# A change to a kernel

A Trainium2 kernel in raw Bass. Each change is traced through the code before it is run; then its result is given, and at the end why.

## The inputs

From the reference program:

~~~python
D_MODEL = 1024
BATCH = 1
SEQ = 1024
DEPTH = 1
DEC_BATCH = 8
DEC_SEQ = 8
PAST_LEN = 8192
PAGE_SIZE = 128
POOL_WINDOWS = (2, 4, 8, 16)
POOL_GROUPS = len(POOL_WINDOWS)
POOL_GROUP_DIM = D_MODEL // 8
POOL_WIDTH = POOL_GROUPS * POOL_GROUP_DIM
POOL_HIST = max(POOL_WINDOWS) - 1
ML_HEADS = 4
ML_WIDTH = D_MODEL
ML_HEAD_DIM = ML_WIDTH // ML_HEADS
ML_CHUNK = 64
M_INIT = -1e30
D_FF = ((8 * D_MODEL + 3 * 256 - 1) // (3 * 256)) * 256
EPS = 1e-6
IN_WIDTHS = (POOL_WIDTH, ML_WIDTH, ML_WIDTH, ML_WIDTH, ML_WIDTH, ML_HEADS, ML_HEADS, D_MODEL, D_MODEL)
N_IN = sum(IN_WIDTHS)
IN_SPLITS = tuple(sum(IN_WIDTHS[:i + 1]) for i in range(len(IN_WIDTHS) - 1))
kernel_name = "hybrid_pool_mlstm_adaln_decode_step"
_drawn_inputs = setup_inputs
def setup_inputs(seed: int = 0) -> dict:
    key = jax.random.key(seed)
    ks = jax.random.split(key, 32)
    nrm = lambda i, shape, s=1.0: jax.random.normal(ks[i], shape, jnp.float32) * s
    D, H, DK = D_MODEL, ML_HEADS, ML_HEAD_DIM
    return {
        "x_prompt": nrm(0, (BATCH, SEQ, D)),
        "x_sample": nrm(1, (DEC_BATCH, DEC_SEQ, D)),
        "c_prompt": nrm(2, (BATCH, D)),
        "c_sample": nrm(3, (DEC_BATCH, D)),
        "state_pool": nrm(4, (DEPTH, DEC_BATCH, POOL_HIST, POOL_WIDTH)),
        "state_mlstm_c": nrm(5, (DEPTH, DEC_BATCH, H, DK, DK), 0.5),
        "state_mlstm_n": nrm(6, (DEPTH, DEC_BATCH, H, DK), 0.5),
        "state_mlstm_m": nrm(7, (DEPTH, DEC_BATCH, H)),
        "g_mix": 1.0 + nrm(8, (DEPTH, D), 0.02),
        "g_ffn": 1.0 + nrm(9, (DEPTH, D), 0.02),
        "g_final": 1.0 + nrm(10, (D,), 0.02),
        "w_ada": nrm(11, (DEPTH, D, 6 * D), 0.5 * D ** -0.5),
        "b_ada": nrm(12, (DEPTH, 6 * D), 0.02),
        "w_in": nrm(13, (DEPTH, D, N_IN), D ** -0.5),
        "b_igate": nrm(14, (DEPTH, H), 0.1),
        "b_fgate": jnp.linspace(3.0, 6.0, H, dtype=jnp.float32)[None, :] + nrm(15, (DEPTH, H), 0.1),
        "w_pool": nrm(16, (DEPTH, POOL_GROUPS, POOL_GROUP_DIM, POOL_GROUP_DIM), POOL_GROUP_DIM ** -0.5),
        "s_pool": 0.5 + nrm(17, (DEPTH, POOL_WIDTH), 0.1),
        "g_head": 1.0 + nrm(18, (DEPTH, ML_WIDTH), 0.02),
        "w_branch_pool": nrm(19, (DEPTH, POOL_WIDTH, D), POOL_WIDTH ** -0.5),
        "w_branch_mlstm": nrm(20, (DEPTH, ML_WIDTH, D), ML_WIDTH ** -0.5),
        "w_out": nrm(21, (DEPTH, D, D), D ** -0.5),
        "w_gate_up": nrm(22, (DEPTH, D, 2 * D_FF), D ** -0.5),
        "w_down": nrm(23, (DEPTH, D_FF, D), D_FF ** -0.5),
    }
def setup_inputs(seed=0):
    import zlib
    import numpy as np
    out = dict(_drawn_inputs(seed))
    spreads = {}
    factors = {'g_ffn': 8.0, 'g_final': 8.604, 's_pool': 3.757, 'g_head': 27.84}
    for name, (base, spread) in spreads.items():
        noise = np.random.default_rng([zlib.crc32(name.encode()), seed]).standard_normal(out[name].shape)
        drawn = base * np.exp(spread * noise) if base else spread * noise
        out[name] = __import__('jax').numpy.asarray(drawn.astype(out[name].dtype))
    for name, factor in factors.items():
        out[name] = (out[name] * factor).astype(out[name].dtype)
    return out
~~~

## The kernel

This version passes the check below. Parts that the changes do not touch are left out, as marked.

~~~python
from contextlib import ExitStack
import concourse.bass as bass
from concourse import mybir
F32 = mybir.dt.float32
F32R = mybir.dt.float32r
ALU = mybir.AluOpType
ACT = mybir.ActivationFunctionType
ds = bass.ds
P = 128
D = 1024
KT = D // P
SEQ = 1024
NB, NT = 8, 8
SMP = NB * NT
T = SEQ + SMP
TT = 9
CH = ((0, 384), (384, 768), (768, T))
GRP = 1 + NB
PW = 512
PG = PW // P
HIST = 15
H = 4
# ... lines 23 to 33 left out
NA = 6 * KT
V_MIX, V_FFN, V_FIN, V_HEAD, V_POOL, V_ADA = 0, 8, 16, 24, 32, 36
NV = V_ADA + NA
SH1, SC1, GT1, SH2, SC2, GT2 = (KT * j for j in range(6))
Z_U, Z_Q, Z_K, Z_V, Z_O, Z_GP, Z_GM, Z_X, Z_D = 0, 4, 12, 20, 28, 36, 44, 52, 60
GATE_COL = PW + 4 * D
# ... lines 40 to 48 stand in the diff
R_COLS = R_L1 + 14
R_L2 = R_L1 + 32
RPC = 23
R_UT = R_L2 + NCK * RPC
# ... lines 53 to 59 stand in the diff
    if n < U_BM:
        return T_BP + 2 * (n - U_BP) + 1
# ... lines 62 to 68 left out
def trunk(nc, x_prompt, x_sample, c_prompt, c_sample, state_pool, state_c, state_n, state_m,
# ... lines 70 to 75 left out
    negg_dram = nc.dram_tensor("negg_rows", (HC, CK), F32).ap()
    tab_s_dram = nc.dram_tensor("tab_s", (5, HC, NT), F32).ap()
    decay_dram = nc.dram_tensor("decay_rows", (2, HC), F32).ap()
    top = ExitStack()
    with top:
        top.enter_context(nc.allow_non_contiguous_dma(reason="single columns of gates, stabilisers and normalisers"))
        def sem(name):
            return top.enter_context(nc.semaphore(name))
        def sb(stack, name, shape, dt=F32):
            return stack.enter_context(nc.sbuf_tensor(name, shape, dt))
        ident = sb(top, "ident", [P, P])
        ones = sb(top, "ones", [P, P])
        vec = sb(top, "vec", [P, NV])
        mod = sb(top, "mod", [P, NA, GRP])
        amp1 = sb(top, "amp1", [P, KT, GRP])
        amp2 = sb(top, "amp2", [P, KT, GRP])
        epsc = sb(top, "epsc", [P, 1])
# ... lines 93 to 96 left out
        act_lo = sb(top, "act_lo", [P, KT, T], F32R)
        stage = sb(top, "stage", [P, 2, T])
        dec = sb(top, "dec", [P, 2, HC])
        colp = sb(top, "colp", [P, 4, HC])
        scol = sb(top, "scol", [SMP, 4, H])
# ... lines 102 to 113 stand in the diff
        hrow = sb(early, "hrow", [NB * HIST, PW])
# ... lines 115 to 120 stand in the diff
        win = sb(mixer, "win", [P, 2, HIST + SEQ])
        mixer.close()
        gtab = ExitStack()
        sb(gtab, "over_xtok", [P, TT * D])
        gates = sb(gtab, "gates", [8, T])
# ... lines 126 to 134 left out
        hmT = sb(top, "hmT", [P, KT, T])
# ... lines 136 to 177 left out
        sq = sb(top, "sq", [P, T])
        ssq = sb(top, "ssq", [P, T])
# ... lines 180 to 184 left out
        dT = sb(brn, "dT", [P, 2, T])
        brn.close()
        ffn = ExitStack()
        a_hi = sb(ffn, "a_hi", [P, 2, T], F32R)
        a_lo = sb(ffn, "a_lo", [P, 2, T], F32R)
# ... lines 190 to 196 stand in the diff
        misc = top.enter_context(nc.psum_tensor("misc", [P, 2, 512], F32))
# ... lines 198 to 213 stand in the diff
        lnterm_ready, cummax_ready, mprow_ready = sem("lnterm_ready"), sem("cummax_ready"), sem("mprow_ready")
        g_ready, gexp_ready, tables_ready = sem("g_ready"), sem("gexp_ready"), sem("tables_ready")
        tables_out, tables_in = sem("tables_out"), sem("tables_in")
        ext_in, d_out = sem("ext_in"), sem("d_out")
        qkv_in, mls_init, chunk_prep = pair("qkv_in"), sem("mls_init"), sem("chunk_prep")
        weights_exp, inter_ready = sem("weights_exp"), sem("inter_ready")
        msq_ready, hstd_ready, hf_ready = sem("msq_ready"), sem("hstd_ready"), sem("hf_ready")
        outs = sem("outs")
        head_in, cs_out = pair("head_in"), pair("cs_out")
        vs_init, head_prep, head_keys, head_kb = sem("vs_init"), sem("head_prep"), sem("head_keys"), sem("head_kb")
        pe_passed, pool_passed = sem("pe_passed"), sem("pool_passed")
        n_ready, nO_ready = sem("n_ready"), sem("nO_ready")
        d_in = pair("d_in")
        yphi_ready = sem("yphi_ready")
        gin_in, oin_in = pair("gin_in"), pair("oin_in")
# ... lines 229 to 239 stand in the diff
            return k % 2, k // 2 + i * (per // 2)
        def wait_full(eng, sems, k, i=0, per=0, inc=1):
            slot, n = turn(k, i, per)
            eng.wait_ge(sems[slot], n * inc + inc)
# ... lines 244 to 247 left out
        def tile(k, c, lo=0, hi=None):
            return dense[:, 3 * (k % 2) + c, lo:CH[c][1] - CH[c][0] if hi is None else hi]
        def tile_wide(k):
            return dense[:, 3 * (k % 2):3 * (k % 2) + 2, 0:384]
        def wide(ap):
            return ap[:, 0:768].rearrange("p (c t) -> p c t", c=2)
        def bank(r, n=512, rows=P):
            return misc[0:rows, r % 2, 0:n]
# ... lines 256 to 258 left out
            return ap.unsqueeze(2).to_broadcast([P, NB, NT])
        def row(ap3, k):
# ... lines 261 to 266 stand in the diff
            def w_cols(w, col, n=P):
                return w[:, ds(col, n)].rearrange("(k p) n -> p k n", p=P)
            def load(n, src, i=0, per=0, kt=KT):
                wait_free(sp, raw_free, n, i, per)
                sp.dma_start(raw[:, n % 2, :].rearrange("p (k n) -> p k n", k=kt), src).then_inc(raw_in[n % 2], 16)
            def ada_load(a, i=0, per=0):
                wait_free(sp, ada_free, a, i, per)
                sp.dma_start(ada_w[:, a % 2, :, :], w_cols(w_ada[0], i * (256 * per) + 256 * a, 256)
# ... lines 275 to 293 stand in the diff
            sp.wait_ge(gates_out, 32)
            for n, h0 in (("ig", 0), ("fg", H)):
                sp.dma_start(tab[n][:, 0:CK], gate_rows_p[h0:h0 + H].rearrange("h (c t) -> (h c) t", t=CK)
                             ).then_inc(gates_in, 16)
                sp.dma_start(tab[n][:, CK:GL], gate_rows_s[h0:h0 + H].rearrange("h (c t) -> (h c) t", t=NT)
                             ).then_inc(gates_in, 16)
# ... lines 300 to 308 stand in the diff
            for j, n in enumerate(("r", "winter", "emt", "wend16", "negg")):
                sp.dma_start(tab_s_dram[j], tab[n][:, CK:GL]).then_inc(tables_out, 16)
            for j, col in enumerate((CK - 1, GL - 1)):
                sp.dma_start(decay_dram[j].rearrange("(r o) -> r o", o=1), tab["winter"][:, col:col + 1]
# ... lines 313 to 319 left out
            sp.dma_start(negg_s[:, :, :].rearrange("p h t -> p (h t)"),
                         tab_s_dram[4].rearrange("r t -> (r t)").partition_broadcast(SMP)).then_inc(tables_in, 16)
            for q in range(4):
                for h in range(H):
                    sp.dma_start(scol[:, q, h:h + 1],
# ... lines 325 to 332 stand in the diff
                col = PW + 3 * D + g * D + (2 * H if g else 0) + P * (j % 2)
                load(U_L2 + j, w_cols(w_in[0], i * 256 + col), i, per)
            def chunk_load(c, ci):
                sp.dma_start(qkv[:, c, :, :], z[Z_Q:Z_O, :, ds(ci * CK, CK)].rearrange("j p t -> p j t")
                             ).then_inc(qkv_in[c], 16)
                src = negg_dram.rearrange("(h c) t -> c h t", h=H)[ds(ci, 1)].rearrange("o h t -> (o h) t")
                sp.dma_start(neggb[:, c, :, :], src.partition_broadcast(P)).then_inc(qkv_in[c], 16)
            for j in range(2):
                l2_load(j)
            sp.wait_ge(x_spilled, 16)
# ... lines 343 to 446 left out
            for tt in range(TT):
                sp.wait_ge(ytok_act, tt + 1)
                sp.wait_ge(ytok_dve, tt + 1)
                dst = y_prompt[0, tt * P:(tt + 1) * P] if tt < 8 else y_sample.rearrange("b t d -> (b t) d")
# ... lines 451 to 454 left out
        def _(pool):
            step = [0]
            def link(ins):
                step[0] += 1
                ins.then_inc(pool_step, 1)
                pool.wait_ge(pool_step, step[0])
            pool.memset(ones[:, :], 1.0).then_inc(consts_ready, 1)
            pool.memset(epsc[:, :], EPS).then_inc(consts_ready, 1)
# ... lines 463 to 468 stand in the diff
            for g in range(PG):
# ... lines 470 to 473 left out
            for s in range(2):
                pool.wait_ge(stage_out[s], 2 * 16)
            for g in range(PG):
                pool.dma_start(ext_p[:, g, HIST:HIST + SEQ], z[Z_U + g, :, 0:SEQ]).then_inc(ext_in, 16)
                pool.dma_start(ext_s[:, g, :, HIST:HIST + NT], smp3(z[Z_U + g, :, SEQ:T])).then_inc(ext_in, 16)
            pool.wait_ge(ext_in, 2 * PG * 16)
            wait_full(pool, round_free, R_COLS + 1)
            for g in range(PG):
                for smp_part in (False, True):
# ... lines 483 to 488 left out
                    src, span, turn_ = ext, 1, 0
                    while span < 2 << g:
                        dst, turn_ = bufs[turn_], 1 - turn_
                        link(pool.tensor_tensor(cut(dst, 2 * span - 1, n), cut(src, 2 * span - 1, n),
                                                cut(src, span - 1, n - span), ALU.add))
                        src, span = dst, 2 * span
                    dst = bufs[turn_]
# ... lines 496 to 540 left out
            with pool.Fori(0, H // 2) as i:
                for s in range(2):
# ... lines 543 to 549 left out
                    pool.sem_inc(pool_passed, 1)
# ... lines 551 to 557 left out
                    pool.sem_inc(pool_passed, 1)
# ... lines 559 to 564 stand in the diff
                kw_ = {} if bias is None else {"bias": bias}
                act.activation(wide(dst), tile_wide(k), func, scale=scale, **kw_)
                return act.activation(dst[:, 768:T], tile(k, 2), func, scale=scale, **kw_)
            def split_hi(n, i=0, per=0):
                wait_full(act, raw_in, n, i, per, inc=16)
                act.activation(w_hi[:, n % 2, :], raw[:, n % 2, :], ACT.Copy).then_inc(hi_ready, 1)
            def modulation(r, m, a=None, i=0, per=0, mdyn=None):
                wait_full(act, round_full, r, i, per)
                if a is not None:
                    act.sem_inc(ada_free[a % 2], 1)
                if mdyn is None:
                    out, b = mod[:, m, :], vec[:, V_ADA + m:V_ADA + m + 1]
# ... lines 577 to 614 stand in the diff
            act.activation(wide(gates[:, :]), dense[0:8, s:s + 2, 0:384], ACT.Identity, bias=gbias[:, 0:1]
                           ).then_inc(gates_ready, 1)
            act.activation(gates[:, 768:T], dense[0:8, s + 2, 0:320], ACT.Identity, bias=gbias[:, 0:1]
                           ).then_inc(gates_ready, 1)
            act.wait_ge(gates_ready, 2)
            act.sem_inc(tile_free[T_GATE % 2], 1)
            split_hi(2)
            def evac(k, part, i=0, per=0):
                if part == 0:
                    wait_full(act, tile_full, k, i, per)
# ... lines 625 to 677 left out
            def chunk_act(c, i, slot):
# ... lines 679 to 685 left out
                if slot in (0, 1):
                    r = rb + 1 + slot
                    wait_full(act, round_full, r, i, 2 * RPC)
                    for a in range(2):
                        h = 2 * slot + a
                        ins = act.activation(kw[:, h, :], bank(r)[:, HD * a:HD * a + HD], ACT.Copy,
                                             scale=cur[:, c, 3, h:h + 1])
# ... lines 693 to 757 left out
            with act.Fori(0, 4) as i:
                for j in range(2):
                    k = T_BM + j
                    wait_full(act, gin_in, 8 + j, i, 2, 16)
                    act.activation(stage[:, k % 2, :], stage[:, k % 2, :], ACT.Sigmoid).then_inc(gsig_ready, 1)
                    wait_full(act, tile_full, k, i, 2)
                    split_hi(U_BM + 2 + j, i, 2)
            for k in range(KT):
                act.wait_ge(m32_ready, k + 1)
                act.activation(act_hi[:, k, :], hmT[:, k, :], ACT.Copy).then_inc(mhi_ready, 1)
            with act.Fori(0, 4) as i:
# ... lines 769 to 776 stand in the diff
            def silu(k, f, i, per=12):
                wait_full(act, tile_full, k, i, per)
                act.wait_ge(a32_ready, i * 2 + (f + 1))
                copy2(k, sil[:, :], ACT.Silu).then_inc(sil_ready, 1)
            def ffn_act(i, last=False):
# ... lines 782 to 796 left out
                for j in (4, 5):
                    wait_full(act, tile_full, last_tile(n + j), i, 12)
# ... lines 799 to 804 left out
            for k in range(KT):
                act.wait_ge(x2_ready, KT * (FI - 1) + k + 1)
# ... lines 807 to 816 stand in the diff
                wait_full(act, tile_full, k)
                if tt >= 2:
                    act.wait_ge(y_out[tt % 2], 16 * (tt // 2))
                act.activation(ytok[0:rows, tt % 2, 0:512], dense[0:rows, 3 * (k % 2), :], ACT.Copy,
                               scale=rcol[0:rows, tt:tt + 1]).then_inc(ytok_act, 1)
        @block.vector
        def _(dve):
# ... lines 824 to 826 left out
            def link(ins):
                steps[0] += 1
                ins.then_inc(dve_step, 1)
                dve.wait_ge(dve_step, now())
# ... lines 831 to 847 left out
            def low_rows(k, src, hi_sem, out_sem):
                dve.wait_ge(hi_sem, k + 1)
                dve.tensor_tensor(act_lo[:, k, :], src, act_hi[:, k, :].bitcast(F32), ALU.subtract).then_inc(out_sem, 1)
# ... lines 851 to 881 stand in the diff
            low_rows(KT - 1, h32[:, (KT - 1) % 2, :], hhi_ready, h_ready)
# ... lines 883 to 906 left out
            for h in range(H):
                c = slice(h * NCK, (h + 1) * NCK)
                link(dve.tensor_tensor_scan(mnext[:, c], rows2[:, 1, c], rows2[:, 0, c], NEG, ALU.max, ALU.add))
            dve.tensor_copy(mprow[:, :].rearrange("p (h c) -> p h c", h=H)[:, :, 1:NCK],
                            mnext[:, :].rearrange("p (h c) -> p h c", h=H)[:, :, 0:NCK - 1]).then_inc(mprow_ready, 1)
# ... lines 912 to 918 stand in the diff
            link(dve.tensor_scalar(tab["negg"][:, :], tab["g"][:, :], -1.0, None, ALU.mult))
            for a, cols in enumerate(parts):
                link(dve.tensor_copy(ngend[:, a:a + 1], tab["negg"][:, cols.stop - 1:cols.stop]))
            dve.tensor_tensor(tab["mt"][:, :], tab["b"][:, :], tab["g"][:, :], ALU.add).then_inc(g_ready, 1)
# ... lines 923 to 925 left out
            wait_full(dve, round_full, R_COLS)
# ... lines 927 to 1082 left out
            with dve.Fori(0, 4) as i:
                enter(i, 6)
                for j in range(2):
# ... lines 1086 to 1096 left out
                    dve.tensor_tensor(x1[:, SEQ:T], gsm[:, 0, :], xin[:, SEQ:T], ALU.add).then_inc(tile_free[k % 2], 1)
                    wait_full(dve, tile_free, k, i, 2)
                    link(dve.tensor_tensor(sq[:, :], x1, x1, ALU.mult))
                    link(dve.tensor_tensor(ssq[:, :], ssq[:, :], sq[:, :], ALU.add))
                    split_lo(U_OUT + 2 + j, i, 2)
                leave(4, 6)
            dve.sem_inc(xsum_ready, 1)
# ... lines 1104 to 1116 stand in the diff
            low_rows(KT - 1, h32[:, (KT - 1) % 2, :], h2hi_ready, h2_ready)
            dve.wait_ge(h2_ready, KT)
            def silu_taken(k, m):
                dve.wait_ge(sil_ready, m)
                dve.sem_inc(tile_free[k % 2], 1)
            def ffn_dve(i, last=False):
# ... lines 1123 to 1140 left out
                for o in range(KT):
# ... lines 1142 to 1150 left out
                    dve.tensor_tensor(smp3(g), smp3(tile(t, 2, 256, 320)), per_batch(gt[:, 1:GRP]), ALU.mult
                                      ).then_inc(tile_free[t % 2], 1)
                    wait_full(dve, tile_free, t, i, 12)
                    dve.tensor_tensor(x1[:, SEQ:T], g, x1[:, SEQ:T], ALU.add).then_inc(x2_ready, 1)
                    if o % 4 == 3 and not last:
                        split_lo(n + 6 + o // 4, i, 6)
            silu_taken(T_FFN, 1)
            split_lo(U_FFN + 2)
# ... lines 1159 to 1178 stand in the diff
                if tt >= 2:
                    dve.wait_ge(y_out[tt % 2], 16 * (tt // 2))
                dve.tensor_scalar(ytok[0:rows, tt % 2, 512:1024], dense[0:rows, 3 * (k % 2) + 1, :],
                                  rcol[0:rows, tt:tt + 1], None, ALU.mult).then_inc(ytok_dve, 1)
        @block.tensor
        def _(pe):
# ... lines 1185 to 1196 left out
            def take(r, i=0, per=0):
                wait_free(pe, round_free, r, i, per)
            def give(ins, r):
                ins.then_inc(round_full[r % 2], 1)
# ... lines 1201 to 1207 left out
            def two_units(n, k, ready):
                for j in range(2):
                    halves(n + j)
                    free_tile(k + j)
                for kk in range(KT):
# ... lines 1213 to 1228 stand in the diff
                for j in range(TT):
                    rows = P if j < 8 else SMP
                    c = j // 3
                    ins = pe.transpose(tile(k, c, P * (j - 3 * c), P * (j - 3 * c) + rows),
                                       xtok[0:rows, j, P * k:P * k + P], ident[0:rows, 0:rows])
                ins.then_inc(tile_full[k % 2], 1)
            def sum_partitions(k, src):
                free_tile(k)
# ... lines 1237 to 1244 stand in the diff
                take(r, i, per)
                for kk in range(KT):
# ... lines 1247 to 1256 stand in the diff
                rb = R_SEG[part]
                def body(i, per):
# ... lines 1259 to 1285 left out
            rows = NB * HIST
# ... lines 1287 to 1416 left out
            with pe.Fori(1, 4) as i:
# ... lines 1418 to 1424 stand in the diff
                for j in range(1 if first else 0, ups):
                    unit(n + j, k + j, i, 6, tper=12)
                wait_full(pe, tile_free, k + 2, i, 12)
# ... lines 1428 to 1436 left out
            with pe.Fori(1, FI - 1) as i:
# ... lines 1438 to 1449 stand in the diff
                if tt < 2:
                    free_tile(k)
                else:
                    pe.wait_ge(ytok_act, tt - 1)
                    pe.wait_ge(ytok_dve, tt - 1)
# ... lines 1455 to 1457 left out
                ins.then_inc(tile_full[k % 2], 1)
# ... lines 1459 to 1475 left out
    for i, shape in enumerate(_OUTS):
# ... lines 1477 to 1480 left out
~~~

## The check

Each version is built for the chip and then run in the instruction-level simulator with its race detector on. The run must end, and the outputs must be finite and agree with the reference within bounds. A version can fail by a data race, a semaphore race, a deadlock, NaN or inf, wrong values, a read of memory that it has not written, or a refusal by the build. The simulator fills memory that was never written with NaN and refuses most reads of bytes that still belong to an earlier tile. The race detector takes semaphore waits and drains, with what follows from them, as order. Queue order serves between TensorE's matmuls and transposes, except in the row-tile case below; on another engine it does not order a compute instruction's write after an earlier compute instruction's read, whatever the distance. It also counts as data races, when nothing orders them, two engines on one PSUM bank and 32-partition quadrant, reads included; two matmuls from different row tiles of one tiling mode into one bank and quadrant; and two Pool instructions in which different Q7 cores both read or both write the same 16 partitions, the cores being counted from each operand's start partition. A wait on an engine's compute instruction covers its earlier compute instructions. Most reads of SBUF or PSUM bytes last written under another tensor's name are refused, padding included.

## Change 1, to the kernel above

~~~diff
--- before.py
+++ after.py
@@ -40,9 +40,11 @@
 U_L1, U_L2, U_BP, U_BM, U_OUT, U_FFN = 1, 29, 53, 57, 65, 73
 T_SS, T_GATE, T_L1, T_L2, T_YP, T_BP, T_BM, T_OUT, T_N2, T_FFN = 8, 9, 10, 38, 62, 66, 74, 82, 90, 91
 T_Y = T_FFN + 6 * FT
-R_VEC, R_CT, R_ADA = 0, 1, 2
+R_CT, R_VEC, R_ADA = 0, 1, 2
 ADA0 = 20
-R_L1 = R_ADA + ADA0
+A_NORM = KT
+R_SS = R_ADA + 2 * (A_NORM - 1)
+R_L1 = R_ADA + ADA0 + 1
 L1_CUTS = ((0, 2), (2, 4), (4, 6), (6, 14))
 R_SEG = (R_L1, R_L1, R_L1 + 2, R_L1 + 4)
 R_GATES = R_L1 + 8
@@ -53,7 +55,11 @@
 R_SMP = R_UT + 2
 RPH = 21
 R_NOUT = R_SMP + H * RPH
-R_Y = R_NOUT + 1
+R_N2 = R_NOUT + 1
+R_Y = R_N2 + 1
+def ada_rounds(a):
+    r = R_ADA + 2 * a + (a >= A_NORM - 1)
+    return r, r + 1
 def last_tile(n):
     if n < U_BP:
         return n + T_GATE
@@ -102,12 +108,13 @@
         negg_s = sb(top, "negg_s", [SMP, H, SMP])
         gbias = sb(top, "gbias", [8, 1])
         mprev = sb(top, "mprev", [HC, 2])
+        rcol = sb(top, "rcol", [P, TT])
         early = ExitStack()
         xtok = sb(early, "xtok", [P, TT, D])
         xn = xtok[:, :, :].rearrange("p j d -> p (j d)")[:, 0:KT * T].rearrange("p (k t) -> p k t", t=T)
         xT = sb(early, "xT", [P, KT, T])
         ada_w = sb(early, "ada_w", [P, 2, KT, 256])
-        xsq = sb(early, "xsq", [P, T])
+        xsq = sb(early, "xsq", [P, 2, T])
         xssq = sb(early, "xssq", [P, T])
         cT = sb(early, "cT", [P, KT, GRP])
         vrow = sb(early, "vrow", [NV, P])
@@ -115,6 +122,7 @@
         early.close()
         h32 = stage
         cc, csig = stage[0:GRP, 0, 0:D], stage[0:GRP, 1, 0:D]
+        mod_rows = negg_s[0:GRP, :, :].rearrange("p h t -> p (h t)")
         mixer = ExitStack()
         ext_p = sb(mixer, "ext_p", [P, PG, HIST + SEQ])
         ext_s = sb(mixer, "ext_s", [P, PG, NB, HIST + NT])
@@ -190,7 +198,6 @@
         a32 = sb(ffn, "a32", [P, 2, T])
         sil = sb(ffn, "sil", [P, T])
         gsm = sb(ffn, "gsm", [P, 2, SMP])
-        rcol = sb(ffn, "rcol", [P, TT])
         ytok = sb(ffn, "ytok", [P, 2, D])
         ffn.close()
         dense = top.enter_context(nc.psum_tensor("dense", [P, 6, 512], F32))
@@ -198,16 +205,18 @@
         def pair(name):
             return [sem(name + "0"), sem(name + "1")]
         consts_ready = sem("consts_ready")
+        c_in = sem("c_in")
         small_in, nrow_in, ulast_in, wpool_in = sem("small_in"), sem("nrow_in"), sem("ulast_in"), sem("wpool_in")
         x_in = [sem(f"x_in{j}") for j in range(3)]
         raw_in, raw_free = pair("raw_in"), pair("raw_free")
         ada_in, ada_free = pair("ada_in"), pair("ada_free")
-        hi_ready, lo_ready = sem("hi_ready"), sem("lo_ready")
+        hi_ready = sem("hi_ready")
         tile_full, tile_free = pair("tile_full"), pair("tile_free")
         round_full, round_free = pair("round_full"), pair("round_free")
-        stage_full, stage_out = sem("stage_full"), pair("stage_out")
+        stage_out = pair("stage_out")
         csig_ready, silu_ready = sem("csig_ready"), sem("silu_ready")
-        ssq_ready, std_ready, x_spilled = sem("ssq_ready"), sem("std_ready"), sem("x_spilled")
+        xsq_ready, ssq_ready, xn_ready = sem("xsq_ready"), sem("ssq_ready"), sem("xn_ready")
+        std_ready, diag_ready, x_spilled = sem("std_ready"), sem("diag_ready"), sem("x_spilled")
         h32_ready, hhi_ready, h_ready = sem("h32_ready"), sem("hhi_ready"), sem("h_ready")
         dve_step, act_step, pool_step = sem("dve_step"), sem("act_step"), sem("pool_step")
         gates_ready, gates_out, gates_in = sem("gates_ready"), sem("gates_out"), sem("gates_in")
@@ -229,11 +238,11 @@
         gsig_ready, osig_ready = sem("gsig_ready"), sem("osig_ready")
         yml32_ready, ymlhi_ready, yml_ready = sem("yml32_ready"), sem("ymlhi_ready"), sem("yml_ready")
         m32_ready, mhi_ready, m_ready = sem("m32_ready"), sem("mhi_ready"), sem("m_ready")
-        xsum_ready, std2_ready = sem("xsum_ready"), sem("std2_ready")
+        xsum_ready, x1n_ready = sem("xsum_ready"), sem("x1n_ready")
         h2f_ready, h2hi_ready, h2_ready = sem("h2f_ready"), sem("h2hi_ready"), sem("h2_ready")
         sil_ready, a32_ready, ahi_ready = sem("sil_ready"), sem("a32_ready"), sem("ahi_ready")
         x2_ready, x2sq_ready, x2sum_ready = sem("x2_ready"), sem("x2sq_ready"), sem("x2sum_ready")
-        rstd3_ready, rcol_ready, xg_ready = sem("rstd3_ready"), sem("rcol_ready"), sem("xg_ready")
+        rcol_ready, xg_ready = sem("rcol_ready"), sem("xg_ready")
         ytok_act, ytok_dve, y_out = sem("ytok_act"), sem("ytok_dve"), pair("y_out")
         def turn(k, i=0, per=0):
             assert per % 2 == 0
@@ -261,6 +270,9 @@
             return ap3[:, ds(k, 1), :].rearrange("p o t -> p (o t)")
         def zrow(k):
             return z[ds(k, 1)].rearrange("o p t -> (o p) t")
+        vecs = ((V_MIX, g_mix[0]), (V_FFN, g_ffn[0]), (V_FIN, g_final), (V_HEAD, g_head[0]), (V_POOL, s_pool[0]),
+                (V_ADA, b_ada[0]))
+        small = 13 * 16
         block = top.enter_context(nc.Block())
         @block.sync
         def _(sp):
@@ -275,19 +287,22 @@
                              ).then_inc(ada_in[a % 2], 16)
             xp = x_prompt[0].rearrange("(j p) d -> p j d", p=P)
             sp.dma_start(xtok[:, 0:8, 0:512], xp[:, :, 0:512]).then_inc(x_in[0], 16)
+            for r, v in vecs:
+                n = v.shape[0] // P
+                sp.dma_start(vrow[r:r + n, :], v.rearrange("(k p) -> k p", p=P)).then_inc(small_in, 16)
             sp.dma_start(xtok[0:SMP, 8, :], x_sample.rearrange("b t d -> (b t) d")).then_inc(x_in[2], 16)
+            ada_load(0)
             sp.dma_start(xtok[:, 0:8, 512:1024], xp[:, :, 512:1024]).then_inc(x_in[1], 16)
-            for a in range(ADA0 // 2):
+            for a in range(1, ADA0 // 2):
                 ada_load(a)
-                if a == 5:
-                    load(0, w_cols(w_in[0], GATE_COL))
-                if a == 7:
-                    load(1, w_cols(w_in[0], 0))
+                if a in (5, 6):
+                    load(a - 5, w_cols(w_in[0], GATE_COL if a == 5 else 0))
+            for j in range(2):
+                ada_load(ADA0 // 2 + j)
+                load(2 + j, w_cols(w_in[0], P * (1 + j)))
             for s in range(2):
                 sp.wait_ge(tile_free[s], KT // 2)
             sp.dma_start(z[Z_X:Z_X + KT].rearrange("k p t -> p k t"), xT[:, :, :]).then_inc(x_spilled, 16)
-            load(2, w_cols(w_in[0], P))
-            load(3, w_cols(w_in[0], 2 * P))
             sp.wait_ge(gates_ready, 2)
             sp.dma_start(gate_rows_p, gates[:, 0:SEQ]).then_inc(gates_out, 16)
             sp.dma_start(gate_rows_s, gates[:, SEQ:T]).then_inc(gates_out, 16)
@@ -300,9 +315,9 @@
             def l1_loads(lo, hi):
                 with sp.Fori(lo, hi) as i:
                     for j in range(2):
-                        ada_load(ADA0 // 2 + j, i, 2)
                         for n in (4 + 2 * j, 5 + 2 * j):
                             load(n, w_cols(w_in[0], i * (4 * P) + P * (n - U_L1)), i, 4)
+                        ada_load(ADA0 // 2 + 2 + j, i, 2)
             l1_loads(0, 4)
             sp.wait_ge(tables_ready, 1)
             sp.dma_start(negg_dram, tab["negg"][:, 0:CK]).then_inc(tables_out, 16)
@@ -325,8 +340,6 @@
                                  tab_s_dram[q, h * NB:(h + 1) * NB].rearrange("b (t o) -> (b t) o", o=1)
                                  ).then_inc(tables_in, 16)
             l1_loads(4, 6)
-            for a in (ADA0 // 2 + 12, ADA0 // 2 + 13):
-                ada_load(a)
             load(28, w_cols(w_in[0], 27 * P))
             def l2_load(j, i=0, per=0):
                 g = j // 2
@@ -463,6 +476,16 @@
             link(pool.memset(ident[:, :], 0.0))
             pool.affine_select(out=ident[:, :], in_=ident[:, :], compare_op=ALU.not_equal, fill=1.0,
                                base=0, pattern=[[-1, P]], channel_multiplier=1).then_inc(consts_ready, 1)
+            for k in range(KT):
+                pool.wait_ge(xsq_ready, k + 1)
+                if k == 0:
+                    pool.tensor_copy(xssq[:, :], xsq[:, 0, :]).then_inc(ssq_ready, 1)
+                else:
+                    pool.wait_ge(ssq_ready, k)
+                    pool.tensor_tensor(xssq[:, :], xssq[:, :], xsq[:, k % 2, :], ALU.add).then_inc(ssq_ready, 1)
+            wait_full(pool, tile_free, T_SS)
+            for k in range(KT):
+                pool.tensor_tensor(xn[:, k, :], xT[:, k, :], xssq[:, :], ALU.mult).then_inc(xn_ready, 1)
             pool.wait_ge(h_ready, KT)
             pool.wait_ge(x_spilled, 16)
             pool.memset(zeros[:, :], 0.0).then_inc(consts_ready, 1)
@@ -559,6 +582,20 @@
                     for b in range(NB):
                         pool.tensor_scalar(kb[:, b, :], ks[:, :], wmask[:, s, b:b + 1], None, ALU.mult
                                            ).then_inc(head_kb, 1)
+            wait_full(pool, tile_free, T_N2)
+            for k in range(KT):
+                if k >= 2:
+                    pool.wait_ge(h2f_ready, k - 1)
+                pool.tensor_tensor((sil[:, :], a32[:, 0, :])[k % 2], hmT[:, k, :], ssq[:, :], ALU.mult
+                                   ).then_inc(x1n_ready, 1)
+            for k in range(KT):
+                pool.wait_ge(x2sq_ready, k + 1)
+                s = (sq, sil)[k % 2][:, :]
+                if k == 0:
+                    pool.tensor_copy(ssq[:, :], s).then_inc(x2sum_ready, 1)
+                else:
+                    pool.wait_ge(x2sum_ready, k)
+                    pool.tensor_tensor(ssq[:, :], ssq[:, :], s, ALU.add).then_inc(x2sum_ready, 1)
         @block.scalar
         def _(act):
             def copy2(k, dst, func=ACT.Copy, scale=1.0, bias=None):
@@ -577,38 +614,61 @@
                 else:
                     out, b = mod[:, ds(mdyn, 1), :].rearrange("p o g -> p (o g)"), vec[:, ds(mdyn + V_ADA, 1)]
                 act.activation(out, bank(r, GRP), ACT.Identity, bias=b).then_inc(round_free[r % 2], 1)
-            vecs = ((V_MIX, g_mix[0]), (V_FFN, g_ffn[0]), (V_FIN, g_final), (V_HEAD, g_head[0]), (V_POOL, s_pool[0]),
-                    (V_ADA, b_ada[0]))
-            act.dma_start(cc[0:1, :], c_prompt).then_inc(small_in, 16)
-            act.dma_start(cc[1:GRP, :], c_sample).then_inc(small_in, 16)
-            for r, v in vecs:
-                n = v.shape[0] // P
-                act.dma_start(vrow[r:r + n, :], v.rearrange("(k p) -> k p", p=P)).then_inc(small_in, 16)
+            def col_std(r):
+                wait_full(act, round_full, r)
+                act.activation(rcol[:, 0:8], bank(r, 8), ACT.Sqrt, scale=1.0 / D, bias=epsc[:, 0:1]).then_inc(std_ready, 1)
+                act.activation(rcol[0:SMP, 8:9], bank(r, 9, SMP)[:, 8:9], ACT.Sqrt, scale=1.0 / D,
+                               bias=epsc[0:SMP, 0:1]).then_inc(std_ready, 1)
+                act.wait_ge(std_ready, 2 * (1 + (R_SS, R_N2, R_Y).index(r)))
+                act.sem_inc(round_free[r % 2], 1)
+            act.dma_start(cc[0:1, :], c_prompt).then_inc(c_in, 16)
+            act.dma_start(cc[1:GRP, :], c_sample).then_inc(c_in, 16)
             act.dma_start(hrow[:, :], state_pool[0].rearrange("b t c -> (b t) c")).then_inc(small_in, 16)
             act.dma_start(gbias[0:H, :], b_igate[0].rearrange("(h o) -> h o", o=1)).then_inc(small_in, 16)
             act.dma_start(gbias[H:2 * H, :], b_fgate[0].rearrange("(h o) -> h o", o=1)).then_inc(small_in, 16)
             for h in range(H):
                 act.dma_start(mprev[h * NB:(h + 1) * NB, 1:2], state_m[0, :, h:h + 1]).then_inc(small_in, 16)
-            act.wait_ge(small_in, 15 * 16)
+            act.wait_ge(c_in, 2 * 16)
             act.activation(csig, cc, ACT.Sigmoid).then_inc(csig_ready, 1)
-            for k in range(KT):
+            def squares(k):
                 wait_full(act, tile_full, k)
-                copy2(k, xT[:, k, :])
-                if k >= 1:
-                    act.wait_ge(ssq_ready, k)
-                copy2(k, xsq[:, :], ACT.Square).then_inc(tile_free[k % 2], 1)
-            act.wait_ge(ssq_ready, KT)
-            act.wait_ge(consts_ready, 3)
-            wait_full(act, tile_full, T_SS)
-            copy2(T_SS, xsq[:, :], ACT.Sqrt, 1.0 / D, epsc[:, 0:1]).then_inc(std_ready, 1)
-            wait_full(act, round_free, R_VEC)
-            for m in range(ADA0):
-                modulation(R_ADA + m, m, m // 2 if m % 2 else None)
-            split_hi(0)
-            split_hi(1)
-            for k in range(KT):
+                if k >= 2:
+                    act.wait_ge(ssq_ready, k - 1)
+                copy2(k, xsq[:, k % 2, :], ACT.Square).then_inc(xsq_ready, 1)
+            def h_high(k):
                 act.wait_ge(h32_ready, k + 1)
                 act.activation(act_hi[:, k, :], h32[:, k % 2, :], ACT.Copy).then_inc(hhi_ready, 1)
+            squares(0)
+            squares(1)
+            act.wait_ge(consts_ready, 3)
+            for a in range(ADA0 // 2):
+                r0, r1 = ada_rounds(a)
+                wait_full(act, round_full, r0)
+                act.sem_inc(ada_free[a % 2], 1)
+                if a == 0:
+                    act.wait_ge(silu_ready, 1)
+                act.activation(mod_rows, bank(r0, 256, GRP), ACT.Copy).then_inc(round_free[r0 % 2], 1)
+                if a + 2 < KT:
+                    squares(a + 2)
+                if a == 0:
+                    wait_full(act, round_free, R_VEC)
+                wait_full(act, round_full, r1)
+                for m in (2 * a, 2 * a + 1):
+                    ins = act.activation(mod[:, m, :], bank(r1, 2 * GRP)[:, GRP * (m % 2):GRP * (m % 2) + GRP],
+                                         ACT.Identity, bias=vec[:, V_ADA + m:V_ADA + m + 1])
+                ins.then_inc(round_free[r1 % 2], 1)
+                if a == A_NORM - 2:
+                    col_std(R_SS)
+                if a == A_NORM - 1:
+                    wait_full(act, tile_full, T_SS)
+                    copy2(T_SS, xssq[:, :]).then_inc(tile_free[T_SS % 2], 1)
+                    split_hi(0)
+                    split_hi(1)
+                if a == A_NORM:
+                    h_high(0)
+            for k in range(1, KT):
+                h_high(k)
+            act.wait_ge(small_in, small)
             wait_full(act, tile_full, T_GATE)
             act.wait_ge(x_spilled, 16)
             s = 3 * (T_GATE % 2)
@@ -769,8 +829,9 @@
                 for j in range(2):
                     wait_full(act, tile_full, T_OUT + j, i, 2)
                     split_hi(U_OUT + 2 + j, i, 2)
+            col_std(R_N2)
             wait_full(act, tile_full, T_N2)
-            copy2(T_N2, sq[:, :], ACT.Sqrt, 1.0 / D, epsc[:, 0:1]).then_inc(std2_ready, 1)
+            copy2(T_N2, ssq[:, :]).then_inc(tile_free[T_N2 % 2], 1)
             for k in range(KT):
                 act.wait_ge(h2f_ready, k + 1)
                 act.activation(act_hi[:, k, :], h32[:, k % 2, :], ACT.Copy).then_inc(h2hi_ready, 1)
@@ -807,10 +868,10 @@
                 if k >= 2:
                     act.wait_ge(x2sum_ready, k - 1)
                 act.activation((sq, sil)[k % 2][:, :], hmT[:, k, :], ACT.Square).then_inc(x2sq_ready, 1)
-            wait_full(act, round_full, R_Y)
-            act.activation(rcol[:, 0:8], bank(R_Y, 8), ACT.Sqrt, scale=1.0 / D, bias=epsc[:, 0:1]).then_inc(rstd3_ready, 1)
-            act.activation(rcol[0:SMP, 8:9], bank(R_Y, 9, SMP)[:, 8:9], ACT.Sqrt, scale=1.0 / D,
-                           bias=epsc[0:SMP, 0:1]).then_inc(rstd3_ready, 1)
+                act.wait_ge(x2sq_ready, k + 1)
+                act.activation(hmT[:, k, :], hmT[:, k, :], ACT.Copy, scale=vec[:, V_FIN + k:V_FIN + k + 1]
+                               ).then_inc(xg_ready, 1)
+            col_std(R_Y)
             act.wait_ge(rcol_ready, 2)
             for tt in range(TT):
                 k, rows = T_Y + tt, P if tt < 8 else SMP
@@ -851,31 +912,44 @@
             dve.sem_inc(a32_ready, 1)
             dve.wait_ge(csig_ready, 1)
             dve.tensor_tensor(cc, cc, csig, ALU.mult).then_inc(silu_ready, 1)
+            def recip_cols(use):
+                dve.wait_ge(std_ready, 2 * use)
+                dve.reciprocal(rcol[:, 0:8], rcol[:, 0:8]).then_inc(rcol_ready, 1)
+                dve.reciprocal(rcol[0:SMP, 8:9], rcol[0:SMP, 8:9]).then_inc(rcol_ready, 1)
+                dve.wait_ge(rcol_ready, 2 * use)
+            def diagonals(dst):
+                for tt in range(TT):
+                    n = P if tt < 8 else SMP
+                    ins = dve.tensor_scalar(dst[:, P * tt:P * tt + n], ident[:, 0:n], rcol[:, tt:tt + 1], None, ALU.mult)
+                ins.then_inc(diag_ready, 1)
+            def take_x(k):
+                wait_full(dve, tile_full, k)
+                dve.wait_ge(xsq_ready, k + 1)
+                dve.tensor_copy(wide(xT[:, k, :]), tile_wide(k))
+                dve.tensor_copy(xT[:, k, 768:T], tile(k, 2)).then_inc(tile_free[k % 2], 1)
+            link(dve.memset(rcol[:, :], 0.0))
+            take_x(0)
+            take_x(1)
+            wait_full(dve, round_full, R_CT)
+            dve.tensor_copy(cT[:, :, :].rearrange("p k g -> p (k g)"), bank(R_CT, KT * GRP)).then_inc(round_free[R_CT % 2], 1)
             wait_full(dve, round_full, R_VEC)
             dve.tensor_copy(vec[:, :], bank(R_VEC, NV)).then_inc(round_free[R_VEC % 2], 1)
-            wait_full(dve, round_full, R_CT)
-            dve.tensor_copy(cT[:, :, :].rearrange("p k g -> p (k g)"), bank(R_CT, KT * GRP)).then_inc(round_free[R_CT % 2], 1)
-            for k in range(KT):
-                wait_full(dve, tile_free, k)
-                if k == 0:
-                    dve.tensor_copy(xssq[:, :], xsq[:, :]).then_inc(ssq_ready, 1)
-                else:
-                    dve.wait_ge(ssq_ready, k)
-                    dve.tensor_tensor(xssq[:, :], xssq[:, :], xsq[:, :], ALU.add).then_inc(ssq_ready, 1)
-            dve.wait_ge(std_ready, 1)
-            dve.reciprocal(xsq[:, :], xsq[:, :]).then_inc(tile_free[T_SS % 2], 1)
-            wait_full(dve, tile_free, T_SS)
-            for k in range(KT):
-                ins = dve.tensor_tensor(xn[:, k, :], xT[:, k, :], xsq[:, :], ALU.mult)
-            link(ins)
-            for m in (2 * KT - 2, 2 * KT - 1):
-                wait_full(dve, round_free, R_ADA + m)
+            for k in range(2, KT):
+                take_x(k)
+            dve.wait_ge(consts_ready, 3)
+            recip_cols(1)
+            dve.wait_ge(ssq_ready, KT)
+            diagonals(xsq[:, 0, :])
+            for r in ada_rounds(A_NORM - 1):
+                wait_full(dve, round_free, r)
+            wait_full(dve, round_free, R_VEC)
             link(dve.scalar_tensor_tensor(out=amp1[:, :, :], in0=mod[:, SC1:SC1 + KT, :], scalar=1.0,
                                           in1=vec[:, V_MIX:V_MIX + KT].unsqueeze(2).to_broadcast([P, KT, GRP]),
                                           op0=ALU.add, op1=ALU.mult))
             split_lo(0)
             split_lo(1)
             for k in range(KT):
+                dve.wait_ge(xn_ready, k + 1)
                 norm_rows(k, xn[:, k, :], amp1, SH1, h32_ready, h_ready)
                 if k:
                     low_rows(k - 1, h32[:, (k - 1) % 2, :], hhi_ready, h_ready)
@@ -912,7 +986,7 @@
             wait_full(dve, round_full, R_GATES + 1)
             dve.tensor_copy(mprev[:, 0:1], bank(R_GATES + 1, 1, HC)).then_inc(round_free[(R_GATES + 1) % 2], 1)
             wait_full(dve, round_free, R_GATES + 1)
-            dve.wait_ge(small_in, 15 * 16)
+            dve.wait_ge(small_in, small)
             dve.wait_ge(cummax_ready, 2)
             for a, cols in enumerate(parts):
                 link(dve.tensor_scalar(tab["g"][:, cols], tab["cm"][:, cols], mprev[:, a:a + 1], None, ALU.max))
@@ -1104,13 +1178,12 @@
             link(dve.scalar_tensor_tensor(out=amp2[:, :, :], in0=mod[:, SC2:SC2 + KT, :], scalar=1.0,
                                           in1=vec[:, V_FFN:V_FFN + KT].unsqueeze(2).to_broadcast([P, KT, GRP]),
                                           op0=ALU.add, op1=ALU.mult))
-            dve.wait_ge(std2_ready, 1)
-            dve.reciprocal(sq[:, :], sq[:, :]).then_inc(tile_free[T_N2 % 2], 1)
-            wait_full(dve, tile_free, T_N2)
+            recip_cols(2)
+            diagonals(sq)
             for k in range(KT):
                 s = (sil, a32[:, 0, :])[k % 2]
                 s = s[:, :]
-                link(dve.tensor_tensor(s, hmT[:, k, :], sq[:, :], ALU.mult))
+                dve.wait_ge(x1n_ready, k + 1)
                 norm_rows(k, s, amp2, SH2, h2f_ready, h2_ready)
                 if k:
                     low_rows(k - 1, h32[:, (k - 1) % 2, :], h2hi_ready, h2_ready)
@@ -1159,20 +1232,7 @@
             with dve.Fori(0, FI - 1) as i:
                 ffn_dve(i)
             ffn_dve(FI - 1, last=True)
-            for k in range(KT):
-                dve.wait_ge(x2sq_ready, k + 1)
-                s = (sq, sil)[k % 2][:, :]
-                if k == 0:
-                    dve.tensor_copy(ssq[:, :], s).then_inc(x2sum_ready, 1)
-                else:
-                    dve.wait_ge(x2sum_ready, k)
-                    dve.tensor_tensor(ssq[:, :], ssq[:, :], s, ALU.add).then_inc(x2sum_ready, 1)
-                dve.tensor_scalar(hmT[:, k, :], hmT[:, k, :], vec[:, V_FIN + k:V_FIN + k + 1], None, ALU.mult
-                                  ).then_inc(xg_ready, 1)
-            dve.wait_ge(rstd3_ready, 2)
-            dve.reciprocal(rcol[:, 0:8], rcol[:, 0:8]).then_inc(rcol_ready, 1)
-            dve.reciprocal(rcol[0:SMP, 8:9], rcol[0:SMP, 8:9]).then_inc(rcol_ready, 1)
-            dve.wait_ge(rcol_ready, 2)
+            recip_cols(3)
             for tt in range(TT):
                 k, rows = T_Y + tt, P if tt < 8 else SMP
                 wait_full(dve, tile_full, k)
@@ -1213,16 +1273,7 @@
                     pe.wait_ge(ready, kk + 1)
                     for j in range(2):
                         products(k + j, n + j, P * kk, kk, kk == KT - 1, act_hi, act_lo)
-            pe.wait_ge(consts_ready, 3)
-            pe.wait_ge(small_in, 15 * 16)
-            give(pe.transpose(bank(R_VEC, NV), vrow[:, :], ident[0:NV, 0:NV]), R_VEC)
-            pe.wait_ge(silu_ready, 1)
-            for k in range(KT):
-                ins = pe.transpose(misc[:, R_CT % 2, GRP * k:GRP * k + GRP], stage[0:GRP, 0, P * k:P * k + P],
-                                   ident[0:GRP, 0:GRP])
-            give(ins, R_CT)
-            pe.wait_ge(x_in[2], 16)
-            for k in range(KT):
+            def turn_x(k):
                 if k % 4 == 0:
                     pe.wait_ge(x_in[k // 4], 16)
                 free_tile(k)
@@ -1237,8 +1288,46 @@
                 for c, (t0, t1) in enumerate(CH):
                     ins = pe.matmul(tile(k, c), ones[:, :], src[:, t0:t1], start=True, stop=True)
                 ins.then_inc(tile_full[k % 2], 1)
-            pe.wait_ge(ssq_ready, KT)
-            sum_partitions(T_SS, xssq)
+            def col_sums(r, src):
+                take(r)
+                for tt in range(TT):
+                    rows = P if tt < 8 else SMP
+                    ins = pe.matmul(misc[0:rows, r % 2, tt:tt + 1], src[:, P * tt:P * tt + rows], ones[:, 0:1],
+                                    start=True, stop=True)
+                give(ins, r)
+            pe.wait_ge(consts_ready, 3)
+            pe.wait_ge(x_in[2], 16)
+            turn_x(0)
+            turn_x(1)
+            pe.wait_ge(silu_ready, 1)
+            for k in range(KT):
+                ins = pe.transpose(misc[:, R_CT % 2, GRP * k:GRP * k + GRP], stage[0:GRP, 0, P * k:P * k + P],
+                                   ident[0:GRP, 0:GRP])
+            give(ins, R_CT)
+            pe.wait_ge(small_in, small)
+            give(pe.transpose(bank(R_VEC, NV), vrow[:, :], ident[0:NV, 0:NV]), R_VEC)
+            for a in range(ADA0 // 2):
+                r0, r1 = ada_rounds(a)
+                wait_full(pe, ada_in, a, inc=16)
+                take(r0)
+                for kk in range(KT):
+                    ins = pe.matmul(bank(r0, 256, GRP), cT[:, kk, :], ada_w[:, a % 2, kk, :],
+                                    start=(kk == 0), stop=(kk == KT - 1))
+                give(ins, r0)
+                if a + 2 < KT:
+                    turn_x(a + 2)
+                take(r1)
+                wait_full(pe, round_free, r0)
+                for col in range(2):
+                    ins = pe.transpose(misc[:, r1 % 2, GRP * col:GRP * col + GRP], mod_rows[:, P * col:P * col + P],
+                                       ident[0:GRP, 0:GRP])
+                give(ins, r1)
+                if a == A_NORM - 2:
+                    pe.wait_ge(ssq_ready, KT)
+                    col_sums(R_SS, xssq)
+                if a == A_NORM - 1:
+                    pe.wait_ge(diag_ready, 1)
+                    sum_partitions(T_SS, xsq[:, 0, :])
             def ada(r, a, col, i=0, per=0, aper=0):
                 if col == 0:
                     wait_full(pe, ada_in, a, i, aper, 16)
@@ -1247,10 +1336,6 @@
                     ins = pe.matmul(bank(r, GRP), ada_w[:, a % 2, kk, P * col:P * col + P], cT[:, kk, :],
                                     start=(kk == 0), stop=(kk == KT - 1))
                 give(ins, r)
-            wait_full(pe, round_free, R_CT)
-            for a in range(ADA0 // 2):
-                for col in range(2):
-                    ada(R_ADA + 2 * a + col, a, col)
             two_units(0, T_GATE, h_ready)
             def l1_part(part):
                 lo, hi = L1_CUTS[part]
@@ -1418,7 +1503,9 @@
                 for j in range(2):
                     unit(U_OUT + j, T_OUT + j, i, 2)
             pe.wait_ge(xsum_ready, 1)
-            sum_partitions(T_N2, ssq)
+            col_sums(R_N2, ssq)
+            pe.wait_ge(diag_ready, 2)
+            sum_partitions(T_N2, sq)
             def ffn_pe(i, first=False, last=False):
                 n, k = U_FFN + 1, T_FFN + 1
                 ups = 3 if last else 4
@@ -1438,12 +1525,7 @@
                 ffn_pe(i)
             ffn_pe(FI - 1, last=True)
             pe.wait_ge(x2sum_ready, KT)
-            take(R_Y)
-            for tt in range(TT):
-                rows = P if tt < 8 else SMP
-                ins = pe.matmul(misc[0:rows, R_Y % 2, tt:tt + 1], ssq[:, P * tt:P * tt + rows], ones[:, 0:1],
-                                start=True, stop=True)
-            give(ins, R_Y)
+            col_sums(R_Y, ssq)
             pe.wait_ge(xg_ready, KT)
             for tt in range(TT):
                 k, rows = T_Y + tt, P if tt < 8 else SMP
~~~

### Trace

1. Hunks in order.
- Rounds: R_CT=0, R_VEC=1, new R_SS=16, R_L1=23, R_N2, `ada_rounds`.
- SBUF: `rcol` moves to `top`, `xsq` gets two slots, and `mod_rows` is a view of `negg_s`.
- Semaphores: `c_in`, `xsq_ready`, `xn_ready`, `diag_ready`, `x1n_ready` are new. `lo_ready`, `stage_full`, `std2_ready`, `rstd3_ready` go.
- SP: `vecs` loads move here, and ada and raw loads are reordered.
- Pool: sums of squares, `xn`, the second norm's products and the last sums.
- Scalar: `col_std`, `squares`, row-form modulation, the T_SS and T_N2 copies, and the final gain on `hmT`.
- Vector: `recip_cols`, `diagonals`, `take_x`; its final loop is removed.
- PE: `turn_x`, `col_sums`, ada with `cT` stationary and a transpose back.

2. Round numbers. a=0 gives (2,3), a=6 gives (14,15), R_SS is 16, a=7 gives (17,18), a=9 gives (21,22), and R_L1=23 follows. Bank 0 frees before R_SS: rounds 0,2,…,14, eight in all. `take(16)` needs 8. The vector wait for round 17 needs 9 on slot 1: 1,3,…,15 and 17 make 9. For round 18 it needs 10 on slot 0: eight, 16 and 18 make 10. The counts agree.

3. Small loads. SP issues 6; scalar issues `hrow`, two `gbias` and four `mprev`, which is 7. `small = 13 * 16` matches. `c_in` gets 2 and is waited at 32. Closed.

4. Does PE read `cT` early, now that its `wait_full(pe, round_free, R_CT)` is gone? `take(r0)` with r0=2 waits for one free on slot 0, and the only one possible is the vector copy of R_CT into `cT`. Closed.

5. `mod_rows`. Scalar writes it after `wait_full(act, round_full, r0)`; PE transposes after `wait_full(pe, round_free, r0)`. The next write waits for round_full of the next r0, a PE instruction issued after those transposes; the Trainium skill's TensorE page says matmuls complete in program order. `vec` as bias is covered by the a==0 wait on R_VEC. Ada shapes: stationary [128,9], moving [128,256], output 9 by 256 fp32 in one bank. Legal.

6. First norm, k=0, a middle k and k=7. Scalar squares tile k into `xsq[:, k % 2]`; for k>=2 `act.wait_ge(ssq_ready, k - 1)` means Pool has taken slot k-2. `take_x` waits `xsq_ready` k+1 before reading the same PSUM banks, so scalar and vector do not meet there. PE refills through `tile_free`, which vector now increments. At k=7, `turn_x(7)` stands in PE's a=5 and `squares(7)` in scalar's a=5. PE's `ssq_ready` wait at a=6 is thus reachable.

7. `rcol` first use. Vector memsets it under `link`, before freeing R_VEC; scalar has waited for that free before `col_std(R_SS)`. Rows 64–127 of column 8 stay 0, so `diagonals` reads written bytes. The write into `xsq[:, 0, :]` waits `ssq_ready` KT, after Pool's last read of slot 0 at k=6. PE waits `diag_ready` 1, then ones times the diagonal gives the broadcast rstd. Scalar copies it to `xssq`; Pool waits T_SS freed, slot 0 at 5: four tiles and T_SS. Closed.

8. Does the load reorder block? `load(2)` needs raw slot 0 freed; scalar's `split_hi(0)` is at a=7 and vector's `split_lo(0)` follows rounds 17 and 18. `ada_load(10)` needs a=8 and `ada_load(11)` a=9; neither needs the spill. At a=8 `h_high(0)` needs only `h32_ready` 1. No cycle in the printed lines. Indices 10–11 are early and 12–23 come from six trips, fourteen as before.

9. Early memory grows 4352 bytes for the `xsq` slot; the total cannot be formed from the printed allocations. The bodies of `split_lo` and `norm_rows` are left out, so uses of removed names there are not judged.

10. Second norm. `recip_cols(2)` waits `std_ready` 4 and brings `rcol_ready` to 4. `diagonals(sq)` follows `col_sums(R_N2)` through scalar's `col_std`. Pool waits T_N2 freed after scalar's copy into `ssq`, and its two buffers are held by `h2f_ready` k-1. Scalar's rewrite of `rcol` is behind `xsum_ready`, a vector increment made after the first diagonals. Closed.

11. Final norm. Scalar's Square and in-place gain are separated by `act.wait_ge(x2sq_ready, k + 1)`; PE transposes wait `xg_ready` KT. Pool's sum waits `x2sq_ready`, and scalar's slot reuse waits `x2sum_ready` k-1. Closed.

12. Who orders scalar's read of the inverted `rcol`? `rcol_ready` is now cumulative: `recip_cols(1)` leaves 2, `recip_cols(2)` 4, `recip_cols(3)` 6. Vector's own wait is `2 * use`. After `col_std(R_Y)` scalar keeps the context line `act.wait_ge(rcol_ready, 2)`. That value was reached in the first norm, so the wait passes at once. Scalar then runs tt=0: `act.activation(ytok[0:rows, tt % 2, 0:512], ..., scale=rcol[0:rows, tt:tt + 1])`. Meanwhile vector, released by `std_ready` 6, runs `dve.reciprocal(rcol[:, 0:8], rcol[:, 0:8])` on the same bytes.

13. Can another wait order them? At tt=0 scalar also waits `tile_full` of T_Y. PE needs only `xg_ready` KT, which is scalar's, and `free_tile(k)`, which concerns earlier ffn tiles freed before `recip_cols(3)`. The `ytok_dve` wait begins at tt=2, too late for tt=0 and 1. `y_out` also starts at tt=2. Nothing between the reciprocal and the tt=0 read forms an edge. If scalar comes first, it scales by the standard deviation rather than its inverse.

14. Weighing. The rounds, first norm, second norm and load order close in the printed lines. The stale threshold 2 on a semaphore now reaching 6 leaves a vector write and a scalar read of `rcol` unordered on every schedule. The detector works by order, so a data race is forecast at the output stage; wrong values could also arise but rank behind it. `std_ready` uses the right cumulative counts, so no semaphore race or deadlock is expected first.

Verdict before the run: it fails with a data race (chance of passing: 3 in 100).

### Result

The version failed with a data race.

~~~text
RaceCondition: Single-core race (core 0)
READ(rcol) without proper synchronization with prior op WRITE(rcol) which is DVE instruction #1209, but this READ is only synchronized with DVE instructions through #1208.
Prior Instruction I-3752 : DVE Reciprocal wait:S[std_ready]>=6 out=[dt.float32@rcol_set:[[9, 128], [1, 8]]] in=[dt.float32@rcol_set:[[9, 128], [1, 8]]]  update:S[rcol_ready]++1
Current Instruction I-2358 : ACT Activation wait:S[tile_full1]>=112 out=[dt.float32@ytok_set:[[2048, 128], [1, 512]]] in=[dt.float32@dense_set+1536:[[3072, 128], [1, 512]], 0, dt.float32@rcol_set:[[9, 128], [1, 1]], 0] func=ActivationFunctionType.Copy  update:S[ytok_act]++1
~~~

## Trying a fix

Steps 12 and 13 found this fault. The write is Vector's first `reciprocal` of `recip_cols(3)`, I-3752, which waits for `std_ready` 6; the read is Scalar's first `ytok` activation, I-2358, covered only through DVE #1208. The kept threshold 2 must become the third use's cumulative 6.

~~~diff
--- before.py
+++ after.py
@@ -873,5 +873,5 @@
                                ).then_inc(xg_ready, 1)
             col_std(R_Y)
-            act.wait_ge(rcol_ready, 2)
+            act.wait_ge(rcol_ready, 6)
             for tt in range(TT):
                 k, rows = T_Y + tt, P if tt < 8 else SMP
~~~

Each `recip_cols` adds two to `rcol_ready`, so 6 is reached only after both reciprocals of the third use, and Scalar's reads then follow them. Vector's third use needs only `std_ready` 6, which `col_std(R_Y)` raises before the new wait, so no cycle arises. No space or other count changes. The remaining risk is a fault in the later output reads or in left-out lines that the first report hid. Chance of passing: 88 in 100.

The patched version passed the check.

The pass confirms the threshold of 6 within this check; the patched version was not run on a chip. The patch cures the fault. It restores the order that the line had before the change, asks for no more than that, and gives up no part of the change. The other printed waits on `rcol_ready`, in `recip_cols`, already count `2 * use`, so no second place needs mending.

## Why change 1 failed

The rule that decides the case is that the threshold of a wait on a cumulative semaphore must reach the count that includes the increment relied on, with the increments of earlier uses counted in; it comes from the code and the message. Before the change the line was sound, because `rcol_ready` had one use and reached 2 only after both reciprocals. The Trainium skill's architecture page says engines run in parallel and synchronize only through semaphores, so a chip could scale by the standard deviation instead of its inverse; not run.

The trace in hindsight. Step 12 decided it, with the counts 2, 4 and 6, and step 13 ruled out the other edges: `tile_full`, `free_tile`, `ytok_dve` and `y_out` do not carry the reciprocal to tt=0. Steps 8 and 9 left open what rested on unprinted lines: a cycle through such lines, the bodies of `split_lo` and `norm_rows`, and the space total. The patched version differs from the failing one only in the threshold, so its pass settles those doubts for the check, along with the round counts and both norms.

To carry over. When a change adds increments to a semaphore ahead of existing ones, for example through a helper called several times, recount every wait on it, including those left in unchanged context lines, against the cumulative count of the increment that the wait relies on.
